# HGRN2 layer: output-gate projection interleaved into the recurrence, with the gate's SiLU rebuilt from Tanh and the weight stream reordered

A Trainium2 kernel in raw Bass, reviewed for correctness before it was run.

## The reference

~~~python
import jax, jax.numpy as jnp
from jax import lax
import numpy as np
D_MODEL = 1024
BATCH = 1
SEQ = 512
DEPTH = 2
N_MIXERS = 2
NORM_EPS = 1e-6
MLA_HEADS = 8
MLA_Q_LORA = 384
MLA_KV_LORA = 256
MLA_NOPE = 128
MLA_ROPE = 64
MLA_V = 128
ROPE_THETA = 10000.0
ATTN_QBLOCK = 128
HG_HEADS = 8
HG_DK = D_MODEL // HG_HEADS
HG_DV = D_MODEL // HG_HEADS
HG_CHUNK = 64
PEER_HEADS = 8
PEER_NKEYS = 128
PEER_EXPERTS = PEER_NKEYS * PEER_NKEYS
PEER_QDIM = 256
PEER_HALF = PEER_QDIM // 2
PEER_TOPK = 16
PEER_TBLOCK = 128
kernel_name = 'hybrid_mla_hgrn2_peer'
def _rmsnorm(x, g):
    xf = x.astype(jnp.float32)
    y = xf * lax.rsqrt(jnp.mean(xf * xf, axis=-1, keepdims=True) + NORM_EPS)
    return (y * g.astype(jnp.float32)).astype(x.dtype)
def _rope_tables(positions):
    inv = ROPE_THETA ** (-jnp.arange(0, MLA_ROPE, 2, dtype=jnp.float32) / MLA_ROPE)
    ang = positions.astype(jnp.float32)[..., None] * inv
    return jnp.cos(ang), jnp.sin(ang)
def _rope(x, cos, sin):
    x1, x2 = jnp.split(x.astype(jnp.float32), 2, axis=-1)
    return jnp.concatenate([x1 * cos - x2 * sin, x2 * cos + x1 * sin], axis=-1).astype(x.dtype)
def _mla(h, cos, sin, w_in, q_norm, w_q_up, kv_norm, w_kv_up, w_out):
    B, S, _ = h.shape
    z = h @ w_in
    c_q = z[..., :MLA_Q_LORA]
    c_kv = z[..., MLA_Q_LORA:MLA_Q_LORA + MLA_KV_LORA]
    k_rope = _rope(z[..., MLA_Q_LORA + MLA_KV_LORA:], cos, sin)
    q = (_rmsnorm(c_q, q_norm) @ w_q_up).reshape(B, S, MLA_HEADS, MLA_NOPE + MLA_ROPE)
    q_nope = q[..., :MLA_NOPE]
    q_rope = _rope(q[..., MLA_NOPE:], cos[:, :, None], sin[:, :, None])
    kv = (_rmsnorm(c_kv, kv_norm) @ w_kv_up).reshape(B, S, MLA_HEADS, MLA_NOPE + MLA_V)
    k_nope = kv[..., :MLA_NOPE]
    v = kv[..., MLA_NOPE:]
    scale = (MLA_NOPE + MLA_ROPE) ** -0.5
    nb = S // ATTN_QBLOCK
    qn_b = (q_nope * scale).reshape(B, nb, ATTN_QBLOCK, MLA_HEADS, MLA_NOPE).swapaxes(0, 1)
    qr_b = (q_rope * scale).reshape(B, nb, ATTN_QBLOCK, MLA_HEADS, MLA_ROPE).swapaxes(0, 1)
    starts = jnp.arange(nb, dtype=jnp.int32) * ATTN_QBLOCK
    kpos = jnp.arange(S, dtype=jnp.int32)
    def block(args):
        qn, qr, start = args
        s = (jnp.einsum('bqhd,bkhd->bhqk', qn, k_nope)
             + jnp.einsum('bqhr,bkr->bhqk', qr, k_rope)).astype(jnp.float32)
        qpos = start + jnp.arange(ATTN_QBLOCK, dtype=jnp.int32)
        mask = kpos[None, :] <= qpos[:, None]
        s = jnp.where(mask, s, -jnp.inf)
        p = jax.nn.softmax(s, axis=-1).astype(v.dtype)
        return jnp.einsum('bhqk,bkhd->bqhd', p, v)
    o = lax.map(block, (qn_b, qr_b, starts))
    o = o.swapaxes(0, 1).reshape(B, S, MLA_HEADS * MLA_V)
    return o @ w_out
def _hgrn2(h, lb, w_in, out_norm, w_out):
    B, S, _ = h.shape
    F = HG_HEADS * HG_DK
    E = HG_HEADS * HG_DV
    z = h @ w_in
    q_pre = z[..., :F]
    f_pre = z[..., F:2 * F]
    i_in = z[..., 2 * F:2 * F + E]
    g_pre = z[..., 2 * F + E:]
    f = lb + (1.0 - lb) * jax.nn.sigmoid(f_pre.astype(jnp.float32))
    log_f = jnp.log(f)
    k = 1.0 - f
    q = jax.nn.silu(q_pre.astype(jnp.float32))
    v = i_in.astype(jnp.float32)
    nc = S // HG_CHUNK
    def chunks(t, d):
        return t.reshape(B, nc, HG_CHUNK, HG_HEADS, d).transpose(1, 0, 3, 2, 4)
    causal = jnp.tril(jnp.ones((HG_CHUNK, HG_CHUNK), dtype=bool))[:, :, None]
    def step(state, inp):
        qc, kc, vc, lfc = inp
        b = jnp.cumsum(lfc, axis=2)
        o_inter = jnp.einsum('bhtd,bhde->bhte', qc * jnp.exp(b), state)
        diff = b[:, :, :, None, :] - b[:, :, None, :, :]
        decay = jnp.where(causal, jnp.exp(jnp.where(causal, diff, 0.0)), 0.0)
        a = jnp.einsum('bhtd,bhsd,bhtsd->bhts', qc, kc, decay)
        o_intra = jnp.einsum('bhts,bhse->bhte', a, vc)
        b_last = b[:, :, -1:, :]
        state = (jnp.exp(b_last[:, :, 0, :])[..., None] * state
                 + jnp.einsum('bhsd,bhse->bhde', kc * jnp.exp(b_last - b), vc))
        return state, o_inter + o_intra
    state0 = jnp.zeros((B, HG_HEADS, HG_DK, HG_DV), jnp.float32)
    _, o = lax.scan(step, state0, (chunks(q, HG_DK), chunks(k, HG_DK), chunks(v, HG_DV), chunks(log_f, HG_DK)))
    o = o.transpose(1, 0, 3, 2, 4).reshape(B, S, HG_HEADS, HG_DV)
    o = o * lax.rsqrt(jnp.mean(o * o, axis=-1, keepdims=True) + NORM_EPS)
    o = o.reshape(B, S, E) * out_norm.astype(jnp.float32) * jax.nn.silu(g_pre.astype(jnp.float32))
    return o.astype(h.dtype) @ w_out
def _peer(h, w_q, sub_keys, u, v):
    B, S, D = h.shape
    xb = h.reshape(B * S // PEER_TBLOCK, PEER_TBLOCK, D)
    def block(xt):
        q = (xt @ w_q).reshape(PEER_TBLOCK, PEER_HEADS, 2, PEER_HALF)
        s = jnp.einsum('thpd,hpnd->thpn', q, sub_keys).astype(jnp.float32)
        s1, i1 = lax.top_k(s[:, :, 0], PEER_TOPK)
        s2, i2 = lax.top_k(s[:, :, 1], PEER_TOPK)
        cand = (s1[..., :, None] + s2[..., None, :]).reshape(PEER_TBLOCK, PEER_HEADS, PEER_TOPK * PEER_TOPK)
        cidx = (i1[..., :, None] * PEER_NKEYS + i2[..., None, :]).reshape(PEER_TBLOCK, PEER_HEADS, PEER_TOPK * PEER_TOPK)
        top, pos = lax.top_k(cand, PEER_TOPK)
        eidx = jnp.take_along_axis(cidx, pos, axis=-1)
        gates = jax.nn.softmax(top, axis=-1)
        act = jax.nn.gelu(jnp.einsum('td,thkd->thk', xt, u[eidx]).astype(jnp.float32), approximate=False)
        return jnp.einsum('thk,thkd->td', (gates * act).astype(xt.dtype), v[eidx])
    return lax.map(block, xb).reshape(B, S, D)
def setup_inputs(seed: int = 0) -> dict:
    key = jax.random.key(seed)
    ks = jax.random.split(key, 20)
    n_a = (DEPTH + N_MIXERS - 1) // N_MIXERS
    n_b = DEPTH // N_MIXERS
    F = HG_HEADS * HG_DK
    E = HG_HEADS * HG_DV
    def nrm(k, shape, scale):
        return jax.random.normal(k, shape, jnp.float32) * scale
    def gain(k, shape):
        return 1.0 + 0.02 * jax.random.normal(k, shape, jnp.float32)
    return {
        'x': nrm(ks[0], (BATCH, SEQ, D_MODEL), 1.0),
        'positions': jnp.broadcast_to(jnp.arange(SEQ, dtype=jnp.int32), (BATCH, SEQ)),
        'ln_mix': gain(ks[1], (DEPTH, D_MODEL)),
        'ln_ffn': gain(ks[2], (DEPTH, D_MODEL)),
        'ln_final': gain(ks[3], (D_MODEL,)),
        'mla_w_in': nrm(ks[4], (n_a, D_MODEL, MLA_Q_LORA + MLA_KV_LORA + MLA_ROPE), D_MODEL ** -0.5),
        'mla_q_norm': gain(ks[5], (n_a, MLA_Q_LORA)),
        'mla_w_q_up': nrm(ks[6], (n_a, MLA_Q_LORA, MLA_HEADS * (MLA_NOPE + MLA_ROPE)), MLA_Q_LORA ** -0.5),
        'mla_kv_norm': gain(ks[7], (n_a, MLA_KV_LORA)),
        'mla_w_kv_up': nrm(ks[8], (n_a, MLA_KV_LORA, MLA_HEADS * (MLA_NOPE + MLA_V)), MLA_KV_LORA ** -0.5),
        'mla_w_out': nrm(ks[9], (n_a, MLA_HEADS * MLA_V, D_MODEL), (MLA_HEADS * MLA_V) ** -0.5),
        'hg_w_in': nrm(ks[10], (n_b, D_MODEL, 2 * F + 2 * E), D_MODEL ** -0.5),
        'hg_lb': nrm(ks[11], (DEPTH, F), 0.5),
        'hg_out_norm': gain(ks[12], (n_b, E)),
        'hg_w_out': nrm(ks[13], (n_b, E, D_MODEL), E ** -0.5),
        'peer_w_q': nrm(ks[14], (DEPTH, D_MODEL, PEER_HEADS * PEER_QDIM), D_MODEL ** -0.5),
        'peer_sub_keys': nrm(ks[15], (DEPTH, PEER_HEADS, 2, PEER_NKEYS, PEER_HALF), PEER_HALF ** -0.5),
        'peer_u': nrm(ks[16], (DEPTH, PEER_EXPERTS, D_MODEL), D_MODEL ** -0.5),
        'peer_v': nrm(ks[17], (DEPTH, PEER_EXPERTS, D_MODEL), (PEER_HEADS * PEER_TOPK) ** -0.5),
    }
def reference(x, positions, ln_mix, ln_ffn, ln_final, mla_w_in, mla_q_norm, mla_w_q_up, mla_kv_norm,
              mla_w_kv_up, mla_w_out, hg_w_in, hg_lb, hg_out_norm, hg_w_out, peer_w_q, peer_sub_keys,
              peer_u, peer_v):
    cos, sin = _rope_tables(positions)
    p = jax.nn.softmax(hg_lb.astype(jnp.float32), axis=0)
    lb_all = jnp.cumsum(p, axis=0) - p[0:1]
    h = x
    for i in range(DEPTH):
        j = i // N_MIXERS
        hn = _rmsnorm(h, ln_mix[i])
        if i % N_MIXERS == 0:
            h = h + _mla(hn, cos, sin, mla_w_in[j], mla_q_norm[j], mla_w_q_up[j], mla_kv_norm[j],
                         mla_w_kv_up[j], mla_w_out[j])
        else:
            h = h + _hgrn2(hn, lb_all[i], hg_w_in[j], hg_out_norm[j], hg_w_out[j])
        h = h + _peer(_rmsnorm(h, ln_ffn[i]), peer_w_q[i], peer_sub_keys[i], peer_u[i], peer_v[i])
    return _rmsnorm(h, ln_final)
_drawn_inputs = setup_inputs
def setup_inputs(seed=0):
    import zlib
    import numpy as np
    out = dict(_drawn_inputs(seed))
    spreads = {}
    factors = {'ln_mix': 3.158,
     'ln_ffn': 41.147,
     'ln_final': 9.027,
     'mla_q_norm': 8.0,
     'mla_kv_norm': 8.0,
     'hg_out_norm': 18.052}
    for name, (base, spread) in spreads.items():
        noise = np.random.default_rng([zlib.crc32(name.encode()), seed]).standard_normal(out[name].shape)
        drawn = base * np.exp(spread * noise) if base else spread * noise
        out[name] = __import__('jax').numpy.asarray(drawn.astype(out[name].dtype))
    for name, factor in factors.items():
        out[name] = (out[name] * factor).astype(out[name].dtype)
    return out
~~~

## The kernel before

This version passed the check below.

Parts that the change does not touch are left out, as marked.

~~~python
from contextlib import ExitStack
import numpy as np
import concourse.bass as bass
from concourse import mybir
ALU = mybir.AluOpType
ACT = mybir.ActivationFunctionType
AX = mybir.AxisListType
F32 = mybir.dt.float32
F32R = mybir.dt.float32r
BF16 = mybir.dt.bfloat16
F16 = mybir.dt.float16
I32 = mybir.dt.int32
U32 = mybir.dt.uint32
P = 128
SEQ, DM = 512, 1024
TT = SEQ // P
KC = DM // P
HEADS = 8
EPS = 1e-6
Q_LORA, KV_LORA, NOPE, ROPE = 384, 256, 128, 64
QC, VC = Q_LORA // P, KV_LORA // P
ATT_SCALE = float(NOPE + ROPE) ** -0.5
THETA = 10000.0
NKEYS, TOPK = 128, 16
HK = HEADS * TOPK
AHEAD = 3
LEVELS = 7
STAIRS = 8 * TOPK + 8
LOWEST = -3.0e38
SMALLEST_F = 2.0 ** -63
INV_2PI = 1.0 / (2.0 * np.pi)
ROUNDER = 12582912.0
TWO_PI = [6.28125, 0.0019350051879882812]
TWO_PI.append(2.0 * np.pi - TWO_PI[0] - TWO_PI[1])
PI_BELOW = 3.1415925
RING = 4
APART = 2
AFTER_VALUES = (TT - 1, *range(TT - 1))
GF = 4
GG = NKEYS // GF
DENSE_T = TT - 1
D = DENSE_T * P
FAR = TT - 1
QUADS = D // 4
HALF_QUADS = 8
HALF_TOK = 4 * HALF_QUADS
HALVES = QUADS // HALF_QUADS
ROWS = 6
EARLY_ROWS = 4
FIRST_GATHER = 12
FIRST_DVE_LOW = 36
ROUTES_AT = 38
FIRST_QUAD, END_QUAD = 41, 118
STREAM = [("z", 7), ("q_up", 6), ("k_up", 2), ("v_up", 2), ("mla_out", 8),
          ("pq0", 16), ("u0", NKEYS), ("v0", NKEYS),
          ("hg_q", 8), ("hg_f", 8), ("hg_g", 8), ("hg_i", 8), ("hg_out", 8),
          ("pq1", 16), ("u1", NKEYS), ("v1", NKEYS)]
BASE, N_TILES = {}, 0
for _name, _n in STREAM:
    BASE[_name] = N_TILES
    N_TILES += _n
C_ID, C_ONE, C_IOTA, C_CAUSAL, C_INV, C_SGN, C_COLS = 0, 128, 256, 384, 512, 513, 514
G_NAMES = [("mix0", KC), ("ffn0", KC), ("mix1", KC), ("ffn1", KC), ("q", QC), ("kv", VC), ("out", KC),
           ("lb0", KC), ("lb1", KC)]
G_AT, G_COLS = {}, 0
for _name, _n in G_NAMES:
    G_AT[_name] = G_COLS
    G_COLS += _n
ARENA = 26304
M_LEVEL, M_IOTA, M_PAIR, M_COLS = SEQ, SEQ + 8 * P, SEQ + 9 * P, SEQ + 9 * P + 2 * TOPK
GATE_UNIT = 4096.0
def quads_before(tile):
    return QUADS * min(max(tile - FIRST_QUAD, 0), END_QUAD - FIRST_QUAD) // (END_QUAD - FIRST_QUAD)
def dots_before(tile):
    first = FIRST_DVE_LOW - RING + 1
    return HK * min(max(tile - first, 0), NKEYS - first) // (NKEYS - first)
def dots_done_by(count):
    return next(t for t in range(NKEYS) if dots_before(t + 1) >= count)
def low_by_dve(n):
    return any(BASE[f"u{k}"] + FIRST_DVE_LOW <= n < BASE[f"v{k}"] + NKEYS for k in range(2))
def lows_before(n):
    return sum(not low_by_dve(k) for k in range(n)), sum(low_by_dve(k) for k in range(n))
class Banks:
    def __init__(self):
        self.bank, self.before, self.ready, self.frees = {}, {}, {}, {}
        self.signals = 0
        self.count = {"act": 0, "dve": 0, "exp": 0, "state": 0, "kd": 0, "sum": 0, "spread": 0}
        self.turn, self.last = {}, {}
    def add(self, key, frees, tile=None, banks=tuple(range(8))):
        n = self.turn.get(banks, 0)
        self.turn[banks] = n + 1
        bank = self.bank[key] = banks[n % len(banks)]
        self.before[key] = self.last.get(bank)
        self.last[bank] = key
        if tile is None:
            self.signals += 1
            self.ready[key] = ("ps_ready", self.signals)
        else:
            self.ready[key] = ("tile_used", tile + 1)
        self.count[frees] += 1
        self.frees[key] = (frees, self.count[frees])
SPREAD_AT = {(5, 6): 0, (6, 3): 1, (6, 6): 2, (7, 3): 3}
ROOTS = [(0, 4), (4, 7), (7, 8)]
def recurrence():
    for n in range(8 * HEADS + 2):
        h, p = divmod(n, 8)
        if n < 8 * HEADS:
            if p == 1:
                yield "kd", h, 0
            yield "a", h, p
            if p == 2:
                yield "st", h, 0
            if (h, p) in SPREAD_AT:
                yield "spread", SPREAD_AT[h, p], 0
        if n >= 2 and (n - 2) % 8 == 7:
            yield "values", (n - 2) // 8, 0
            yield "ho", (n - 2) // 8, 0
        if n % 8 == 0 and n >= 16:
            yield "hss", n // 8 - 2, 0
    yield "spread", 4, 0
    yield "project", 0, 0
    yield "hss", HEADS - 1, 0
    yield "spread", 5, 0
    yield "spread", 6, 0
    yield "project", 2, 0
    yield "spread", 7, 0
def plan():
    b = Banks()
    def norm(k):
        for c in range(KC):
            b.add(("xT", k, c), "dve")
    def eight(name, last_tile, frees, banks=tuple(range(8))):
        for n in range(8):
            b.add((name, n), frees, last_tile if n == 7 else None, banks)
# ... lines 135 to 147 left out
    for n in range(4 * HEADS + AHEAD + 1):
# ... lines 149 to 152 left out
        if n > AHEAD and (n - AHEAD) % 4 == 0:
            b.add(("o", (n - AHEAD) // 4 - 1), "dve", None, (6, 7))
    eight("mla_out", BASE["mla_out"] + 7, "dve")
    def peer(layer):
        norm(2 * layer + 1)
# ... lines 158 to 162 left out
        for n in range(2 * DENSE_T):
            b.add((f"v{layer}", n), "dve", BASE[f"v{layer}"] + NKEYS - 1 if n == 2 * DENSE_T - 1 else None,
                  (4, 5, 6, 7, 0, 1))
    peer(0)
    norm(2)
    for n in range(8):
        b.add(("hg_q", n), "act", BASE["hg_q"] + n)
    for n in range(8):
        b.add(("hg_f", n), "act", BASE["hg_f"] + n)
    for n in range(8):
        b.add(("hg_g", n), "act", BASE["hg_g"] + n)
    eight("hg_i", BASE["hg_i"] + 7, "act", (2, 3, 0, 1, 4, 5, 6, 7))
    for what, h, p in recurrence():
        if what == "a":
            b.add(("a", h, p), "dve", None, (0, 1))
        elif what not in ("values", "project"):
            b.add((what, h), *{"spread": ("spread", None, (4,)), "kd": ("kd", None, (4,)), "st": ("state", None, (5,)),
                               "ho": ("act", None, (6, 7)), "hss": ("sum", None, (5,))}[what])
    eight("hg_out", BASE["hg_out"] + 7, "dve", (0, 1, 2, 3, 6, 7, 5, 4))
    peer(1)
    return b
def model(nc, x, pos, consts, masks, gains, fgain, frows, mla_t, hg_t, pq_t, keys_t, u_t, u_rows, v_t, out):
    jobs = plan()
    ctx = ExitStack()
    with ctx:
        def sb(name, shape, dt=F32):
            return ctx.enter_context(nc.sbuf_tensor(name, shape, dt))
        sems = {}
        def sem(name):
            if name not in sems:
                sems[name] = ctx.enter_context(nc.semaphore(name))
            return sems[name]
        acts_dram = nc.dram_tensor("acts_dram", [NKEYS, P, D], F32, kind="Internal").ap()
        gates_dram = nc.dram_tensor("gates_dram", [GG, P, HALVES, GF, HALF_TOK], F32, kind="Internal").ap()
        PS = ctx.enter_context(nc.psum_tensor("PS", [P, 8, 512], F32))
# ... lines 198 to 267 left out
        row = [cut(22176 + DM * n, DM) for n in range(EARLY_ROWS)]
        row += [cut(11264 + DM * n, DM) for n in range(ROWS - EARLY_ROWS)]
        gk, gq, gb, gg_, gv = (cut(4096 * n, HEADS, SEQ) for n in range(5))
        def keys_and_queries(h, m):
            both = arena[:, h * SEQ:h * SEQ + SEQ]
# ... lines 273 to 277 left out
        kdec, kdT = cut(R0 + 3072, SEQ), cut(R0 + 3584, TT, P)
        a_sb = cut(R0 + 4096, 2, SEQ)
        state = cut(R0 + 5120, 3, P)
        lbt = cut(26272, 4, KC)
        mean_sq, root_sq, rstd = (cut(25984 + 32 * n, HEADS, TT) for n in range(3))
        spread_by = gb[:, 0:2, :].rearrange("p n (c t) -> p n c t", t=P)
        final_gain = cut(0, DM)
        final = cut(1024, TT, DM)
        ps_ready, tile_used = sem("ps_ready"), sem("tile_used")
        freed = {who: sem(f"{who}_freed") for who in ("act", "dve", "exp", "state", "kd", "sum", "spread")}
        hi_ready, pool_low, dve_low = sem("hi_ready"), sem("pool_low"), sem("dve_low")
        landed = [sem(f"landed{n}") for n in range(RING)]
        x_in = [sem(f"x_in{t}") for t in range(TT)]
        act_stored = [sem(f"act_stored{n}") for n in range(RING)]
        act_loaded = [sem(f"act_loaded{n}") for n in range(RING)]
        gate_stored = [sem(f"gate_stored{n}") for n in range(2)]
        gate_loaded = [sem(f"gate_loaded{n}") for n in range(2)]
        row_in = [sem(f"row_in{n}") for n in range(ROWS)]
        gelu_done = sem("gelu_done")
# ... lines 297 to 299 left out
        def tile_order(k):
            return AFTER_VALUES if k in (2, 4) else tuple(range(TT))
        def chunked(ap):
            return ap.rearrange("p (c t) -> p c t", t=P)
        def PSb(key):
            return PS[:, jobs.bank[key], :]
        def ready(eng, key):
            name, count = jobs.ready[key]
            eng.wait_ge(sem(name), count)
        def free(ins, key):
            return ins.then_inc(freed[jobs.frees[key][0]], 1)
        def was_freed(eng, key):
            frees, count = jobs.frees[key]
            eng.wait_ge(freed[frees], count)
        def wait_low(eng, n):
            by_pool, by_dve = lows_before(n)
# ... lines 316 to 344 left out
        def _(sp):
            def load_tile(n, src, slot):
                if n >= RING:
                    wait_low(sp, n - RING)
                sp.dma_start(w_raw[:, slot, :], src).then_inc(landed[slot], 16)
            def load_range(name, count, first=0):
                tiles = blocks[name]
                for k in range(first, first + count):
# ... lines 353 to 355 left out
            sp.dma_start(const[:, :], consts).then_inc(sem("const_in"), 16)
            sp.dma_start(gain[:, :], gains).then_inc(sem("gain_in"), 16)
            load_range("z", 2)
            sp.dma_start(posi, pos.partition_broadcast(P)).then_inc(sem("pos_in"), 16)
# ... lines 360 to 418 left out
        def _(pool):
            def lows(first, end):
                for n in range(first, end):
                    pool.wait_ge(hi_ready, n + 1)
                    pool.tensor_tensor(w_lo[:, n % RING, :], w_raw[:, n % RING, :], f32(w_hi[:, n % RING, :]),
                                       ALU.subtract).then_inc(pool_low, 1)
            def gather(layer, first, end):
                for k in range(first, end):
                    if k >= ROWS:
# ... lines 428 to 442 left out
            def take_diff(n):
# ... lines 444 to 447 left out
                if k == 0:
                    b4 = chunked(gb[:, h, :])
                    ins = pool.tensor_tensor(chunked(d), b4[:, :, P - 1:P].broadcast_to([P, TT, P]), b4,
                                             ALU.subtract)
                else:
                    m = P >> k
                    bb = gb[:, h, :].rearrange("p (b m) -> p b m", m=2 * m)
                    ins = pool.tensor_tensor(d.rearrange("p (b m) -> p b m", m=2 * m), bb,
                                             bb[:, :, m - 1:m].broadcast_to([P, SEQ // (2 * m), 2 * m]),
                                             ALU.subtract)
                ins.then_inc(sem("level_diff"), 1)
            lows(0, BASE["u0"] + FIRST_GATHER)
            gathers(0)
            lows(BASE["hg_q"], BASE["hg_i"] + 8)
            pool.wait_ge(sem("cumulated"), HEADS)
            for n in range(8 * HEADS):
                take_diff(n)
                if n in range(11, 11 + 2 * RING, 2):
                    lows(BASE["hg_out"] + (n - 11) // 2, BASE["hg_out"] + (n - 11) // 2 + 1)
            lows(BASE["hg_out"] + RING, BASE["u1"] + FIRST_GATHER)
            gathers(1)
        @block.scalar
        def _(act):
            step = [0]
            def chain(ins):
                step[0] += 1
                ins.then_inc(sem("act_step"), 1)
                act.wait_ge(sem("act_step"), step[0])
            def high(n, slot, lap):
                act.wait_ge(landed[slot], lap * 16 + 16)
                if n >= RING:
                    act.wait_ge(tile_used, n - (RING - 1))
                act.activation(w_hi[:, slot, :], w_raw[:, slot, :], ACT.Copy).then_inc(hi_ready, 1)
            def next_high(n):
                if n + RING < N_TILES:
                    high(n + RING, n % RING, (n + RING) // RING)
# ... lines 484 to 498 left out
            def norm(k, last_tile=None):
# ... lines 500 to 507 left out
                for c in range(KC):
                    g = G_AT[["mix0", "ffn0", "mix1", "ffn1"][k]] + c
                    ready(act, ("xT", k, c))
                    act.activation(x_hi[:, c, :], PSb(("xT", k, c)), ACT.Copy,
                                   scale=gain[:, g:g + 1]).then_inc(sem("x_high"), 1)
            norm(0)
            for n in range(2):
# ... lines 515 to 527 left out
            for m in range(5):
                act.wait_ge(sem("latent"), m + 1)
                act.activation(x_hi[:, m, :], zT[:, m, :], ACT.Copy).then_inc(sem("latent_high"), 1)
            for m in range(16):
                if m < 8:
# ... lines 533 to 556 left out
            def head_high(h):
                ready(act, ("o", h))
                act.activation(x_hi[:, h, :], PSb(("o", h)), ACT.Copy).then_inc(sem("o_high"), 1)
            for n in range(AHEAD):
                exponent(n)
# ... lines 562 to 578 left out
            def experts(layer):
# ... lines 580 to 605 left out
                def move_gates(q):
# ... lines 607 to 610 left out
                    act.activation(
                        gate_st[:, h % 2].rearrange("p g f t -> p (g f) t")[:, :, 4 * k:4 * k + 4],
                        PS[:, 4 + q % 4, :].rearrange("p (t e) -> p e t", t=4),
                        ACT.Copy, scale=1.0 / GATE_UNIT).then_inc(gate_moved, 1)
                def far_gelu_of(b):
                    part = slice(b * HK // 4, (b + 1) * HK // 4)
                    act.wait_ge(sem("dotted"), HK * layer + (b + 1) * HK // 4)
                    act.activation(far_gelu[:, part], far_act[:, part], ACT.Gelu).then_inc(sem("far_gelu"), 1)
                def product_high(c):
                    act.wait_ge(sem("product_made"), NKEYS * layer + c + 1)
# ... lines 621 to 627 left out
                for s in range(2 * NKEYS):
# ... lines 629 to 635 left out
                    if s < 2 * NKEYS - APART:
                        next_high(bu + s)
                    for b in range(4):
                        if s == dots_done_by((b + 1) * HK // 4) + 1:
# ... lines 640 to 643 left out
            norm(2, BASE["v0"] + NKEYS - 1)
            for n in range(8):
                ready(act, ("hg_q", n))
                free(act.activation(gq[:, n, :], PSb(("hg_q", n)), ACT.Silu), ("hg_q", n))
                next_high(BASE["hg_q"] + n)
            for n in range(8):
                ready(act, ("hg_f", n))
                ins = free(act.activation(gb[:, n, :], PSb(("hg_f", n)), ACT.Sigmoid), ("hg_f", n))
                next_high(BASE["hg_f"] + n)
            for n in range(8):
                ready(act, ("hg_g", n))
                free(act.activation(gg_[:, n, :], PSb(("hg_g", n)), ACT.Silu), ("hg_g", n))
                next_high(BASE["hg_g"] + n)
            for h in range(HEADS):
                act.wait_ge(sem("forget"), h + 1)
                if h >= 2:
                    act.wait_ge(sem("cumulated"), h - 1)
                act.activation(diff[:, h % 2, :], gb[:, h, :], ACT.Ln).then_inc(sem("forget_log"), 1)
                if h % 2:
                    next_high(BASE["hg_i"] + h // 2)
            def values_out(n):
                ready(act, ("hg_i", n))
                free(act.activation(vrec[:, n // 2, (n % 2) * 512:(n % 2) * 512 + 512],
                                    PSb(("hg_i", n)), ACT.Copy), ("hg_i", n))
            def decay(h):
                act.wait_ge(sem("cumulated"), h + 1)
                if h >= 2:
                    was_freed(act, ("st", h - 2))
                    act.wait_ge(sem("q_decayed"), h - 1)
                act.activation(e_all[:, h % 2, :], gb[:, h, :], ACT.Exp).then_inc(sem("decay"), 1)
# ... lines 674 to 686 left out
            def head_out(h):
                ready(act, ("ho", h))
                act.activation(gk[:, h, :], PSb(("ho", h)), ACT.Square).then_inc(sem("head_sq"), 1)
                free(act.activation(gq[:, h, :], PSb(("ho", h)), ACT.Copy), ("ho", h))
            def roots(b):
# ... lines 692 to 702 left out
            def gated_high(h):
                act.wait_ge(sem("gated"), h + 1)
                act.activation(x_hi[:, h, :], gq[:, h, :], ACT.Copy).then_inc(sem("gated_high"), 1)
            for n in range(2):
                values_out(n)
            was_freed(act, ("hg_i", 1))
            decay(0)
            for n in range(2):
# ... lines 711 to 713 left out
            for h in range(HEADS):
                if h >= 1:
                    decay(h)
                for k in range(8):
                    if 8 * h + k >= 2:
                        level_exp(8 * h + k)
                    if k == 2:
                        ready(act, ("kd", h))
                        free(act.activation(kdT.rearrange("p a b -> p (a b)"), PSb(("kd", h)), ACT.Copy),
                             ("kd", h))
                    if k == 3 and h >= 1:
                        head_out(h - 1)
                    if h == 1 and k % 2 == 0:
                        next_high(BASE["hg_i"] + 4 + k // 2)
                    if (h, k) == (5, 2):
                        roots(0)
                    if (h, k) in ((5, 4), (6, 1), (6, 4), (7, 1)):
                        diagonal({(5, 4): 0, (6, 1): 1, (6, 4): 2, (7, 1): 3}[h, k], 0)
                    if (h, k) in ((6, 1), (6, 6), (7, 1), (7, 6)):
                        gated_high({(6, 1): 0, (6, 6): 1, (7, 1): 2, (7, 6): 3}[h, k])
            roots(1)
            diagonal(4, 1)
            diagonal(5, 1)
            head_out(HEADS - 1)
# ... lines 738 to 744 left out
            for n in range(8 - APART):
                next_high(BASE["hg_out"] + n)
            experts(1)
            rstd_of_resid(4)
        @block.vector
        def _(dve):
# ... lines 751 to 766 left out
            def scale_rows(k, i):
                t = tile_order(k)[i]
                reciprocal_root(k, i)
                dve.tensor_scalar(scaled[:, t, :], resid[:, t, :], stat[:, t:t + 1], None, ALU.mult)\
                   .then_inc(sem("scaled"), 1)
            def norm(k, name=None, scale=scale_rows):
                for i in range(TT + 2):
                    if name is not None and i < TT:
# ... lines 775 to 781 left out
                for c in range(KC):
                    g = G_AT[["mix0", "ffn0", "mix1", "ffn1"][k]] + c
                    dve.wait_ge(sem("x_high"), KC * k + c + 1)
                    free(dve.scalar_tensor_tensor(x_lo[:, c, :], PSb(("xT", k, c)), gain[:, g:g + 1],
                                                  f32(x_hi[:, c, :]), ALU.mult, ALU.subtract),
                         ("xT", k, c))
            def add_to_resid(name, t):
                if name in ("v0", "v1") and t == FAR:
                    dve.wait_ge(sem("far_added"), HK * (1 if name == "v0" else 2))
                    dve.sem_inc(sem("resid_done"), 1)
                    return
# ... lines 793 to 871 left out
            dve.tensor_tensor(lbt[:, 2, :], gain[:, G_AT["lb0"]:G_AT["lb0"] + KC],
                              gain[:, G_AT["lb1"]:G_AT["lb1"] + KC], ALU.max).then_inc(sem("bound"), 1)
            dve.wait_ge(sem("bound"), 1)
            both = gain[:, G_AT["lb0"]:G_AT["lb0"] + 2 * KC].rearrange("p (s k) -> p s k", s=2)
# ... lines 876 to 948 left out
            def experts(layer):
# ... lines 950 to 1033 left out
                def product_low(c):
                    dve.wait_ge(sem("product_high"), NKEYS * layer + c + 1)
                    dve.tensor_tensor(product_at(x_lo, c), product[:, c % RING, :].rearrange("p (t n) -> p t n", n=P),
                                      product_at(f32(x_hi), c), ALU.subtract).then_inc(sem("product_low"), 1)
                octet = 0
                for s in range(FIRST_DVE_LOW - RING + 1, 2 * NKEYS):
                    if s == ROUTES_AT - 4:
                        gates()
                    if s == ROUTES_AT + 1:
                        routes()
                    while octet < QUADS // 2 and 2 * octet < quads_before(s + 2):
                        make_onehots(octet)
                        octet += 1
# ... lines 1047 to 1052 left out
                    for b in range(4):
                        if s == dots_done_by((b + 1) * HK // 4) + 3:
                            far_weights(b)
                    if s >= NKEYS:
                        far_add(s - NKEYS)
                    if s + RING - 1 < 2 * NKEYS:
                        low(bu + s + RING - 1)
            experts(0)
            norm(2, "v0")
            for h in range(HEADS):
                was_freed(dve, ("hg_f", h))
                chain(dve.tensor_scalar(gb[:, h, :], gb[:, h, :], lbt[:, 3, h:h + 1], lbt[:, 1, h:h + 1],
                                        ALU.mult, ALU.add))
                chain(dve.tensor_scalar(gk[:, h, :], gb[:, h, :], -1.0, 1.0, ALU.mult, ALU.add))
                dve.tensor_scalar(gb[:, h, :], gb[:, h, :], SMALLEST_F, None, ALU.max)\
                   .then_inc(sem("forget"), 1)
            dve.wait_ge(sem("mask_in"), 16)
            for h in range(HEADS):
                dve.wait_ge(sem("forget_log"), h + 1)
# ... lines 1072 to 1088 left out
            def mask_level(n):
# ... lines 1090 to 1104 left out
                where = where.rearrange("p (b m) -> p b m", m=m).unsqueeze(1).broadcast_to([P, TT, blocks, m])
                free(dve.copy_predicated(kept, where, given), ("a", h, p))
            def states(h):
                ready(dve, ("st", h))
                st = PSb(("st", h))
                if h >= 1:
                    ready(dve, ("ho", h - 1))
                chain(dve.tensor_copy(state[:, 0, :], st[:, 0:P]))
                for c in (1, 2):
                    ins = dve.scalar_tensor_tensor(state[:, c, :], state[:, c - 1, :],
                                                   e_all[:, h % 2, c * P + P - 1:c * P + P],
                                                   st[:, c * P:(c + 1) * P], ALU.mult, ALU.add)
                    chain(ins) if c == 1 else free(ins, ("st", h))
            def gate_head(h):
                was_freed(dve, ("ho", h))
                was_freed(dve, ("hg_g", h))
                g = G_AT["out"] + h
                dve.scalar_tensor_tensor(gq[:, h, :], gq[:, h, :], gain[:, g:g + 1], gg_[:, h, :],
                                         ALU.mult, ALU.mult).then_inc(sem("head_gain"), 1)
            def head_mean(h):
                ready(dve, ("hss", h))
                free(dve.tensor_scalar(mean_sq[:, h, :], PSb(("hss", h))[:, 0:TT], 1.0 / P, EPS, ALU.mult, ALU.add),
                     ("hss", h))
            def head_rstd(b):
                first, last = ROOTS[b]
                dve.wait_ge(sem("head_root"), b + 1)
                dve.reciprocal(rstd[:, first:last, :], root_sq[:, first:last, :]).then_inc(sem("head_rstd"), 1)
            def gated(h):
                ready(dve, ("spread", h))
                dve.wait_ge(sem("head_gain"), h + 1)
                free(dve.tensor_tensor(gq[:, h, :], gq[:, h, :], PSb(("spread", h)), ALU.mult), ("spread", h))
                was_freed(dve, ("spread", h))
                dve.sem_inc(sem("gated"), 1)
            def gated_low(h):
                dve.wait_ge(sem("gated_high"), h + 1)
                dve.tensor_tensor(x_lo[:, h, :], gq[:, h, :], f32(x_hi[:, h, :]), ALU.subtract)\
                   .then_inc(sem("gated_low"), 1)
            for n in range(8 * HEADS):
                h, k = divmod(n, 8)
                scale_level(n)
                if n >= 2:
                    mask_level(n - 2)
                if k == 1 and h >= 2:
                    head_mean(h - 2)
                if k == 4 and h >= 1:
                    gate_head(h - 1)
                if k == 5:
                    dve.wait_ge(sem("decay"), h + 1)
                    states(h)
                if k == 7:
                    dve.wait_ge(sem("level_x"), (h + 1) * LEVELS)
                    dve.tensor_tensor(gq[:, h, :], gq[:, h, :], e_all[:, h % 2, :], ALU.mult)\
                       .then_inc(sem("q_decayed"), 1)
                if (h, k) == (5, 3):
# ... lines 1159 to 1190 left out
        def _(pe):
            def begin(key):
                if jobs.before[key] is not None:
                    was_freed(pe, jobs.before[key])
            def end(mm, key):
                return mm.then_inc(sem(jobs.ready[key][0]), 1)
            def three(ps, wh, wl, xh, xl, start, stop):
                pe.matmul(ps, wh, xh, start=start, stop=False)
                pe.matmul(ps, wh, xl, start=False, stop=False)
# ... lines 1200 to 1259 left out
            projection("z", 6)
            def blocks_of(name, count, kcs, x_at):
                for m in range(count):
                    begin((name, m))
# ... lines 1264 to 1310 left out
            def experts(layer):
# ... lines 1312 to 1331 left out
                def route_rows():
                    for n in range(3):
                        pe.wait_ge(*((sem("routed"), layer + 1) if n < 2 else (sem("gates"), layer + 1)))
                        for t in range(DENSE_T):
                            src = ids[:, n, t, :] if n < 2 else top[:, t].rearrange("p h k -> p (h k)")
                            mm = pe.transpose(PS[:, 4 + n, t * P:(t + 1) * P], src, ident)
                        mm.then_inc(sem("routeT_ps"), 1)
                def spread(q):
                    pe.wait_ge(sem("routeT"), layer + 1)
                    pe.wait_ge(onehots, QUADS // 2 * layer + q // 2 + 1)
# ... lines 1342 to 1363 left out
                for c in range(NKEYS - APART):
                    wait_low(pe, bv + c)
                    pe.wait_ge(sem("product_low"), NKEYS * layer + c + 1)
                    for n in range(2 * DENSE_T):
                        if c == 0 and n == 4:
                            pe.wait_ge(gelu_done, NKEYS * (layer + 1) + 2)
                        mm = value_rows(c, n)
                    mm.then_inc(tile_used, 1)
                for t in range(DENSE_T):
                    for c in range(NKEYS - APART, NKEYS):
                        if t == 0:
                            wait_low(pe, bv + c)
                            pe.wait_ge(sem("product_low"), NKEYS * layer + c + 1)
                        for n in (2 * t, 2 * t + 1):
                            mm = value_rows(c, n)
                        if t == DENSE_T - 1 and c < NKEYS - 1:
                            mm.then_inc(tile_used, 1)
                pe.wait_ge(gelu_done, NKEYS * (layer + 1) + 4)
            experts(0)
            norm(2)
            for name in ("hg_q", "hg_f", "hg_g"):
                for m in range(8):
                    projection(name, m, 2 if name == "hg_q" else None)
            token_major("hg_i", 8, 0, lambda kc: None, APART)
            def upper(ap, p):
                return ap.rearrange("p (b s m) -> p b s m", s=2, m=P >> p)[:, :, 1]
            for what, h, p in recurrence():
                if what == "kd":
                    begin(("kd", h))
                    pe.wait_ge(sem("k_decayed"), h + 1)
                    for c in range(TT):
                        mm = pe.transpose(PSb(("kd", h))[:, c * P:(c + 1) * P], kdec[:, c * P:(c + 1) * P],
                                          ident)
                    end(mm, ("kd", h))
                elif what == "a":
                    begin(("a", h, p))
                    x = h * LEVELS + p - 1
                    if p:
# ... lines 1402 to 1412 left out
                elif what == "st":
# ... lines 1414 to 1417 left out
                    for c in range(TT - 1):
                        mm = pe.matmul(PSb(("st", h))[:, c * P:(c + 1) * P], kdT[:, c, :],
                                       vrec[:, c, h * P:(h + 1) * P], start=True, stop=True)
                    end(mm, ("st", h))
                elif what == "hss":
                    begin(("hss", h))
                    pe.wait_ge(sem("head_sq"), h + 1)
                    for c in range(TT):
                        mm = pe.matmul(PSb(("hss", h))[:, c:c + 1], gk[:, h, c * P:(c + 1) * P], ones[:, 0:1],
                                       start=True, stop=True)
                    end(mm, ("hss", h))
                elif what == "spread":
                    begin(("spread", h))
                    pe.wait_ge(sem("diagonal"), h + 1)
                    for c in range(TT):
                        mm = pe.matmul(PSb(("spread", h))[:, c * P:(c + 1) * P], ones, spread_by[:, h % 2, c, :],
                                       start=True, stop=True)
                    end(mm, ("spread", h))
                elif what == "project":
                    for kc in (h, h + 1):
                        wait_low(pe, BASE["hg_out"] + kc)
                        pe.wait_ge(sem("gated_low"), kc + 1)
                        for n in range(4):
                            half_row("hg_out", 8, 0, kc, n)
                elif what == "values":
                    begin(("ho", h))
                    was_freed(pe, ("a", h, LEVELS))
                    for c in range(TT):
                        t = slice(c * P, (c + 1) * P)
                        mm = pe.matmul(PSb(("ho", h))[:, t], vrec[:, c, h * P:(h + 1) * P], a_sb[:, h % 2, t],
                                       start=c == 0, stop=False, skip_group_check=True)
                    mm.then_inc(sem("a_used"), 1)
                else:
                    was_freed(pe, ("st", h))
                    pe.wait_ge(sem("q_decayed"), h + 1)
                    for c in range(1, TT):
                        t = slice(c * P, (c + 1) * P)
                        mm = pe.matmul(PSb(("ho", h))[:, t], state[:, c - 1, :], gq[:, h, t], start=False,
                                       stop=c == TT - 1, skip_group_check=True)
                    end(mm, ("ho", h))
            for kc in range(4):
                for n in range(4, 8):
                    mm = half_row("hg_out", 8, 0, kc, n)
                mm.then_inc(tile_used, 1)
            token_major("hg_out", 8, 0, lambda kc: pe.wait_ge(sem("gated_low"), kc + 1), APART, 4)
            experts(1)
def _constants():
# ... lines 1465 to 1483 left out
    return c, (m.view(np.uint32) >> 16).astype(np.uint16)
def _across_tiles(w):
    n = w.shape[1]
    return w.reshape(KC, P, n // P, P).transpose(2, 1, 0, 3).reshape(n // P, P, KC * P)
# ... lines 1488 to 1493 left out
def kernel(**inputs):
# ... lines 1495 to 1497 left out
    a = {k: np.asarray(v) for k, v in inputs.items()}
    cat = np.concatenate
    w_in = a["mla_w_in"][0]
    r = w_in[:, Q_LORA + KV_LORA:]
    swap = cat([r[:, ROPE // 2:], r[:, :ROPE // 2]], 1)
    z = cat([w_in[:, :Q_LORA + KV_LORA], r, r, swap, swap], 1)
    q_up = a["mla_w_q_up"][0].reshape(Q_LORA, HEADS, NOPE + ROPE)
    qr = q_up[:, :, NOPE:]
    qs = cat([qr[:, :, ROPE // 2:], qr[:, :, :ROPE // 2]], 2)
    q_all = cat([q_up[:, :, :NOPE].reshape(Q_LORA, -1), qr.reshape(Q_LORA, -1), qs.reshape(Q_LORA, -1)], 1)
    kv_up = a["mla_w_kv_up"][0].reshape(KV_LORA, HEADS, 2 * P)
    mla_t = cat([_across_tiles(z), _block_tiles(q_all), _block_tiles(kv_up[:, :, :P].reshape(KV_LORA, -1)),
                 kv_up[:, :, P:].reshape(VC, P, DM), a["mla_w_out"][0].reshape(8, P, DM)], 0)
    hg = a["hg_w_in"][0]
    hg_t = cat([_across_tiles(hg[:, :2 * DM]), _across_tiles(hg[:, 3 * DM:]),
                hg[:, 2 * DM:3 * DM].reshape(8, P, DM), a["hg_w_out"][0].reshape(8, P, DM)], 0)
    pq_t = np.stack([_across_tiles(w) for w in a["peer_w_q"]])
    keys = a["peer_sub_keys"].reshape(2, 16, NKEYS, P).transpose(0, 3, 1, 2)
    u_t = a["peer_u"].reshape(2, NKEYS, NKEYS, KC, P).transpose(0, 1, 4, 3, 2).reshape(2, NKEYS, P, DM)
    u_rows = a["peer_u"].reshape(2 * NKEYS * NKEYS, DM)
    v_t = a["peer_v"].reshape(2, NKEYS, NKEYS, DM)
    gains = cat([_columns(g) for g in (a["ln_mix"][0], a["ln_ffn"][0], a["ln_mix"][1], a["ln_ffn"][1],
                                       a["mla_q_norm"][0], a["mla_kv_norm"][0], a["hg_out_norm"][0],
                                       a["hg_lb"][0], a["hg_lb"][1])], 1)
    consts, masks = _constants()
    arrays = {
        "x": a["x"][0], "pos": a["positions"], "consts": consts, "masks": masks, "gains": gains,
        "fgain": a["ln_final"][None], "frows": a["ln_ffn"], "mla_t": mla_t, "hg_t": hg_t, "pq_t": pq_t, "keys_t": keys,
        "u_t": u_t, "u_rows": u_rows, "v_t": v_t,
    }
    arrays = {f"in_{k}": np.ascontiguousarray(v) for k, v in arrays.items()}
    nc = _bacc.Bacc("TRN2", target_bir_lowering=False, num_devices=1)
    args = [nc.dram_tensor(k, v.shape, _mybir.dt.from_np(v.dtype), kind="ExternalInput").ap()
            for k, v in arrays.items()]
    args.append(nc.dram_tensor("out_0", (SEQ, DM), _mybir.dt.float32, kind="ExternalOutput").ap())
# ... lines 1533 to 1536 left out
~~~

## The change

The output-gate projection `hg_g` no longer runs as a block before the recurrence. Its eight weight tiles are streamed after `hg_i`, and PE issues their matmuls a few at a time between the recurrence's own matmuls, accumulating in PSUM bank 6. ScalarE evaluates `tanh(z/2)`, which shares a table set with Exp, VectorE forms `(tanh + 1) * z`, and the missing factor 0.5 is folded once into the `out` gain. The weight ring's high and low splits are spread over the recurrence steps to match.

~~~diff
--- before.py
+++ after.py
@@ -52,9 +52,9 @@
 ROUTES_AT = 38
 FIRST_QUAD, END_QUAD = 41, 118
 STREAM = [("z", 7), ("q_up", 6), ("k_up", 2), ("v_up", 2), ("mla_out", 8),
           ("pq0", 16), ("u0", NKEYS), ("v0", NKEYS),
-          ("hg_q", 8), ("hg_f", 8), ("hg_g", 8), ("hg_i", 8), ("hg_out", 8),
+          ("hg_q", 8), ("hg_f", 8), ("hg_i", 8), ("hg_g", 8), ("hg_out", 8),
           ("pq1", 16), ("u1", NKEYS), ("v1", NKEYS)]
 BASE, N_TILES = {}, 0
 for _name, _n in STREAM:
     BASE[_name] = N_TILES
@@ -83,9 +83,9 @@
 class Banks:
     def __init__(self):
         self.bank, self.before, self.ready, self.frees = {}, {}, {}, {}
         self.signals = 0
-        self.count = {"act": 0, "dve": 0, "exp": 0, "state": 0, "kd": 0, "sum": 0, "spread": 0}
+        self.count = {"act": 0, "dve": 0, "exp": 0, "state": 0, "kd": 0, "sum": 0, "spread": 0, "gate": 0}
         self.turn, self.last = {}, {}
     def add(self, key, frees, tile=None, banks=tuple(range(8))):
         n = self.turn.get(banks, 0)
         self.turn[banks] = n + 1
@@ -100,9 +100,18 @@
         self.count[frees] += 1
         self.frees[key] = (frees, self.count[frees])
 SPREAD_AT = {(5, 6): 0, (6, 3): 1, (6, 6): 2, (7, 3): 3}
 ROOTS = [(0, 4), (4, 7), (7, 8)]
+def gate_parts(h, p):
+    n = 8 * h + p
+    return 2 if 4 <= n < 6 * HEADS - 2 and (n - 4) % 6 < 4 else 0
+def gate_finished(n):
+    return n // 6 if n % 6 == 3 and n // 6 < HEADS else None
 def recurrence():
+    part = 0
+    while part < KC:
+        yield "gate", 0, part
+        part += 1
     for n in range(8 * HEADS + 2):
         h, p = divmod(n, 8)
         if n < 8 * HEADS:
             if p == 1:
@@ -111,8 +120,11 @@
             if p == 2:
                 yield "st", h, 0
             if (h, p) in SPREAD_AT:
                 yield "spread", SPREAD_AT[h, p], 0
+            for k in range(gate_parts(h, p)):
+                yield "gate", part // KC, part % KC
+                part += 1
         if n >= 2 and (n - 2) % 8 == 7:
             yield "values", (n - 2) // 8, 0
             yield "ho", (n - 2) // 8, 0
         if n % 8 == 0 and n >= 16:
@@ -168,17 +180,18 @@
     for n in range(8):
         b.add(("hg_q", n), "act", BASE["hg_q"] + n)
     for n in range(8):
         b.add(("hg_f", n), "act", BASE["hg_f"] + n)
-    for n in range(8):
-        b.add(("hg_g", n), "act", BASE["hg_g"] + n)
-    eight("hg_i", BASE["hg_i"] + 7, "act", (2, 3, 0, 1, 4, 5, 6, 7))
+    eight("hg_i", BASE["hg_i"] + 7, "act", (2, 3, 6, 0, 1, 4, 5, 7))
     for what, h, p in recurrence():
         if what == "a":
             b.add(("a", h, p), "dve", None, (0, 1))
+        elif what == "gate":
+            if p == 0:
+                b.add(("hg_g", h), "gate", BASE["hg_g"] + h, (6,))
         elif what not in ("values", "project"):
             b.add((what, h), *{"spread": ("spread", None, (4,)), "kd": ("kd", None, (4,)), "st": ("state", None, (5,)),
-                               "ho": ("act", None, (6, 7)), "hss": ("sum", None, (5,))}[what])
+                               "ho": ("act", None, (7,)), "hss": ("sum", None, (5,))}[what])
     eight("hg_out", BASE["hg_out"] + 7, "dve", (0, 1, 2, 3, 6, 7, 5, 4))
     peer(1)
     return b
 def model(nc, x, pos, consts, masks, gains, fgain, frows, mla_t, hg_t, pq_t, keys_t, u_t, u_rows, v_t, out):
@@ -283,9 +296,9 @@
         spread_by = gb[:, 0:2, :].rearrange("p n (c t) -> p n c t", t=P)
         final_gain = cut(0, DM)
         final = cut(1024, TT, DM)
         ps_ready, tile_used = sem("ps_ready"), sem("tile_used")
-        freed = {who: sem(f"{who}_freed") for who in ("act", "dve", "exp", "state", "kd", "sum", "spread")}
+        freed = {who: sem(f"{who}_freed") for who in ("act", "dve", "exp", "state", "kd", "sum", "spread", "gate")}
         hi_ready, pool_low, dve_low = sem("hi_ready"), sem("pool_low"), sem("dve_low")
         landed = [sem(f"landed{n}") for n in range(RING)]
         x_in = [sem(f"x_in{t}") for t in range(TT)]
         act_stored = [sem(f"act_stored{n}") for n in range(RING)]
@@ -457,14 +470,16 @@
                                              ALU.subtract)
                 ins.then_inc(sem("level_diff"), 1)
             lows(0, BASE["u0"] + FIRST_GATHER)
             gathers(0)
-            lows(BASE["hg_q"], BASE["hg_i"] + 8)
+            lows(BASE["hg_q"], BASE["hg_g"] + 2)
             pool.wait_ge(sem("cumulated"), HEADS)
             for n in range(8 * HEADS):
                 take_diff(n)
-                if n in range(11, 11 + 2 * RING, 2):
-                    lows(BASE["hg_out"] + (n - 11) // 2, BASE["hg_out"] + (n - 11) // 2 + 1)
+                if n in (6, 9, 11):
+                    lows(BASE["hg_g"] + n // 3, BASE["hg_g"] + n // 3 + 1) if n < 11 else                         lows(BASE["hg_g"] + RING, BASE["hg_g"] + RING + 1)
+                elif n >= 14 and n % 6 == 2 and (n - 8) // 6 < HEADS:
+                    lows(BASE["hg_g"] + RING + (n - 8) // 6, BASE["hg_g"] + RING + (n - 8) // 6 + 1)
             lows(BASE["hg_out"] + RING, BASE["u1"] + FIRST_GATHER)
             gathers(1)
         @block.scalar
         def _(act):
@@ -649,19 +664,21 @@
             for n in range(8):
                 ready(act, ("hg_f", n))
                 ins = free(act.activation(gb[:, n, :], PSb(("hg_f", n)), ACT.Sigmoid), ("hg_f", n))
                 next_high(BASE["hg_f"] + n)
-            for n in range(8):
-                ready(act, ("hg_g", n))
-                free(act.activation(gg_[:, n, :], PSb(("hg_g", n)), ACT.Silu), ("hg_g", n))
-                next_high(BASE["hg_g"] + n)
             for h in range(HEADS):
                 act.wait_ge(sem("forget"), h + 1)
                 if h >= 2:
                     act.wait_ge(sem("cumulated"), h - 1)
                 act.activation(diff[:, h % 2, :], gb[:, h, :], ACT.Ln).then_inc(sem("forget_log"), 1)
                 if h % 2:
                     next_high(BASE["hg_i"] + h // 2)
+            next_high(BASE["hg_i"] + 4)
+            next_high(BASE["hg_i"] + 5)
+            def gate_tanh(h):
+                ready(act, ("hg_g", h))
+                act.activation(gg_[:, h, :], PSb(("hg_g", h)), ACT.Tanh, scale=0.5).then_inc(sem("gate_tanh"), 1)
+                next_high(BASE["hg_g"] + h)
             def values_out(n):
                 ready(act, ("hg_i", n))
                 free(act.activation(vrec[:, n // 2, (n % 2) * 512:(n % 2) * 512 + 512],
                                     PSb(("hg_i", n)), ACT.Copy), ("hg_i", n))
@@ -722,10 +739,12 @@
                         free(act.activation(kdT.rearrange("p a b -> p (a b)"), PSb(("kd", h)), ACT.Copy),
                              ("kd", h))
                     if k == 3 and h >= 1:
                         head_out(h - 1)
-                    if h == 1 and k % 2 == 0:
+                    if (h, k) in ((0, 4), (0, 6)):
                         next_high(BASE["hg_i"] + 4 + k // 2)
+                    if gate_finished(8 * h + k) is not None:
+                        gate_tanh(gate_finished(8 * h + k))
                     if (h, k) == (5, 2):
                         roots(0)
                     if (h, k) in ((5, 4), (6, 1), (6, 4), (7, 1)):
                         diagonal({(5, 4): 0, (6, 1): 1, (6, 4): 2, (7, 1): 3}[h, k], 0)
@@ -1058,8 +1077,10 @@
                     if s + RING - 1 < 2 * NKEYS:
                         low(bu + s + RING - 1)
             experts(0)
             norm(2, "v0")
+            out_gain = gain[:, G_AT["out"]:G_AT["out"] + HEADS]
+            chain(dve.tensor_scalar(out_gain, out_gain, 0.5, None, ALU.mult))
             for h in range(HEADS):
                 was_freed(dve, ("hg_f", h))
                 chain(dve.tensor_scalar(gb[:, h, :], gb[:, h, :], lbt[:, 3, h:h + 1], lbt[:, 1, h:h + 1],
                                         ALU.mult, ALU.add))
@@ -1120,8 +1141,12 @@
                 was_freed(dve, ("hg_g", h))
                 g = G_AT["out"] + h
                 dve.scalar_tensor_tensor(gq[:, h, :], gq[:, h, :], gain[:, g:g + 1], gg_[:, h, :],
                                          ALU.mult, ALU.mult).then_inc(sem("head_gain"), 1)
+            def gate_silu(h):
+                dve.wait_ge(sem("gate_tanh"), h + 1)
+                free(dve.scalar_tensor_tensor(gg_[:, h, :], gg_[:, h, :], 1.0, PSb(("hg_g", h)), ALU.add, ALU.mult),
+                     ("hg_g", h))
             def head_mean(h):
                 ready(dve, ("hss", h))
                 free(dve.tensor_scalar(mean_sq[:, h, :], PSb(("hss", h))[:, 0:TT], 1.0 / P, EPS, ALU.mult, ALU.add),
                      ("hss", h))
@@ -1145,8 +1170,10 @@
                 if n >= 2:
                     mask_level(n - 2)
                 if k == 1 and h >= 2:
                     head_mean(h - 2)
+                if gate_finished(n) is not None:
+                    gate_silu(gate_finished(n))
                 if k == 4 and h >= 1:
                     gate_head(h - 1)
                 if k == 5:
                     dve.wait_ge(sem("decay"), h + 1)
@@ -1380,9 +1407,9 @@
                             mm.then_inc(tile_used, 1)
                 pe.wait_ge(gelu_done, NKEYS * (layer + 1) + 4)
             experts(0)
             norm(2)
-            for name in ("hg_q", "hg_f", "hg_g"):
+            for name in ("hg_q", "hg_f"):
                 for m in range(8):
                     projection(name, m, 2 if name == "hg_q" else None)
             token_major("hg_i", 8, 0, lambda kc: None, APART)
             def upper(ap, p):
@@ -1432,8 +1459,18 @@
                     for c in range(TT):
                         mm = pe.matmul(PSb(("spread", h))[:, c * P:(c + 1) * P], ones, spread_by[:, h % 2, c, :],
                                        start=True, stop=True)
                     end(mm, ("spread", h))
+                elif what == "gate":
+                    n = BASE["hg_g"] + h
+                    w = slice(p * P, (p + 1) * P)
+                    if p == 0:
+                        wait_low(pe, n)
+                        begin(("hg_g", h))
+                    mm = three(PSb(("hg_g", h)), w_hi[:, n % RING, w], w_lo[:, n % RING, w], x_hi[:, p, :],
+                               x_lo[:, p, :], p == 0, p == KC - 1)
+                    if p == KC - 1:
+                        end(mm, ("hg_g", h))
                 elif what == "project":
                     for kc in (h, h + 1):
                         wait_low(pe, BASE["hg_out"] + kc)
                         pe.wait_ge(sem("gated_low"), kc + 1)
@@ -1508,10 +1545,10 @@
     kv_up = a["mla_w_kv_up"][0].reshape(KV_LORA, HEADS, 2 * P)
     mla_t = cat([_across_tiles(z), _block_tiles(q_all), _block_tiles(kv_up[:, :, :P].reshape(KV_LORA, -1)),
                  kv_up[:, :, P:].reshape(VC, P, DM), a["mla_w_out"][0].reshape(8, P, DM)], 0)
     hg = a["hg_w_in"][0]
-    hg_t = cat([_across_tiles(hg[:, :2 * DM]), _across_tiles(hg[:, 3 * DM:]),
-                hg[:, 2 * DM:3 * DM].reshape(8, P, DM), a["hg_w_out"][0].reshape(8, P, DM)], 0)
+    hg_t = cat([_across_tiles(hg[:, :2 * DM]), hg[:, 2 * DM:3 * DM].reshape(8, P, DM),
+                _across_tiles(hg[:, 3 * DM:]), a["hg_w_out"][0].reshape(8, P, DM)], 0)
     pq_t = np.stack([_across_tiles(w) for w in a["peer_w_q"]])
     keys = a["peer_sub_keys"].reshape(2, 16, NKEYS, P).transpose(0, 3, 1, 2)
     u_t = a["peer_u"].reshape(2, NKEYS, NKEYS, KC, P).transpose(0, 1, 4, 3, 2).reshape(2, NKEYS, P, DM)
     u_rows = a["peer_u"].reshape(2 * NKEYS * NKEYS, DM)
~~~

## The check

The check is the build for the chip, then a run in the instruction-level simulator with its race detector on. The run must end, and the outputs must be finite and agree with the reference within bounds. The ways it can end:

A. it passes
B. a data race: two accesses to the same memory (SBUF, PSUM or DRAM) that nothing orders, a PSUM bank conflict among them
C. a semaphore race: a wait that different increments can meet, or an increment or clear that is not ordered with a wait and can change what the wait sees
D. deadlock or hang: instructions wait on each other for ever, whether the build finds the cycle, the simulator stops, or the run times out
E. NaN or inf turns up in an output or on the way
F. wrong values: finite, but they differ from the reference by more than the check allows
G. a read of memory that was never written or still holds another tile's data, or an access out of bounds
H. the build refuses the kernel: no space, an operand or instruction that the hardware rules do not allow, or a check of the builder such as low-precision accumulation
I. the chip stops the program with an error

## The review, before the run

Let I, G and O be the bases of `hg_i`, `hg_g` and `hg_out`, with G = I+8 and O = G+8. Slots repeat every RING = 4 tiles.

**Checked and found safe**
- Gate parts: 8 come up front. Then n = 4..45 holds seven periods of 4×2 parts, so the total is 64. Gate k (k ≥ 1) ends on PE at n = 6k+1, and its tanh comes at n = 6k+3.
- `tile_used` stays in tile order: `hg_i`, then one `end(mm, ("hg_g", h))` per gate, then `hg_out`.
- Bank 6: PE writes and ACT reads after `ready`. DVE reads after `gate_tanh` and signals `gate_freed`, and the next `begin` waits for that. The first gate follows `("hg_i", 2)`, and `("hg_out", 4)` follows `("hg_g", 7)`.
- `ho` on bank 7 alone: `values` h at n = 8h+9 needs `head_out(h-1)` at n = 8h+3.
- `x_hi` and `x_lo`: the last gate matmul is at n = 43. ACT waits for it in `gate_tanh(7)` at n = 45, before `gated_high(0)` at n = 49. `gated_low` follows `gated_high`.
- `gate_head` waits for `gate_freed`, so it sees the finished `gg_`. The algebra is right: silu(z) = 0.5·z·(1 + tanh(z/2)).
- The `out` gain is halved once, in a chained instruction. The `hg_t` host order matches STREAM. The SP load list is not shown and is assumed to follow STREAM.
- Start-up closes: high(G) and high(G+1) need only tiles I+4 and I+5 used. `token_major` releases those one by one.
- The Pool lows cover G+2..O+3 once each, at n = 6, 9, 11, 14, 20, 26, 32, 38, 44 and 50. No cycle shows.

**Least trusted: the order of `hi_ready` increments**

`hi_ready` is one count. Pool's `pool.wait_ge(hi_ready, n + 1)` means "tile n's high is written" only if ACT issues the highs in tile order.

ACT's new order is as follows:
- Before the loop, `next_high(BASE["hg_i"] + 4)` and `+ 5` give highs G and G+1. The count is then G+2.
- At n = 3, `gate_finished(3)` is 0, so `gate_tanh(0)` runs. It ends with `next_high(BASE["hg_g"] + h)`, which is high(G+4). The count becomes G+3.
- At n = 4, `next_high(BASE["hg_i"] + 4 + k // 2)` is high(G+2). The count becomes G+4.
- At n = 6 comes high(G+3). The count becomes G+5.

Nothing holds high(G+4) back. Its slot was released by gate 0, and its load needs only low(G), which is done early.

Pool's low of G+2 comes after `take_diff(6)` and waits for `hi_ready >= G+3`. The increment that meets this is high(G+4), which writes another slot. Pool then reads `w_hi[:, (G+2) % RING, :]`, which ACT writes only later in its program.

The only other path is through the two-slot `diff` ring. `take_diff(6)` presumably waits for the scaling of level 4, hence for `level_exp(4)`. ACT issues high(G+2) after `level_exp(4)`, so that path does not cover it.

Timing probably hides the fault. The high takes about 1 µs, while scaling plus `take_diff` takes longer, so the values may be right. No semaphore orders ACT's write and Pool's read, however.

The same hole reaches `w_raw`. SP loads G+6 over that slot after low(G+2), which no longer proves that ACT finished reading it.

G+3's low, at Pool n = 9, is rescued by `level_exp(7)`, which follows high(G+3). From G+4 on the counts agree again.

The increments come from one engine in a fixed order, so this is an unordered memory access rather than an ambiguous wait. A detector that follows which increment met the wait reports it. One that merges everything signalled so far could miss it.

Chances: A 18%, B 66%, C 5%, D 4%, E 1%, F 3%, G 1%, H 2%, I 0%.

Forecast: B

## The result

The version failed with a data race.

~~~text
RaceCondition: Single-core race (core 0)
READ(w_hi) without proper synchronization with prior op WRITE(w_hi) which is Activation instruction #917, but this READ is only synchronized with Activation instructions through #916.
Prior Instruction I-7803 : ACT Activation wait:S[tile_used]>=320 out=[dt.float32r@w_hi_set+3072:[[4096, 128], [1, 1024]]] in=[dt.float32@w_raw_set+3072:[[4096, 128], [1, 1024]], 0, 1, 0] func=ActivationFunctionType.Copy  update:S[hi_ready]++1
Current Instruction I-3982 :  PL TensorTensor wait:S[hi_ready]>=324 out=[dt.float32r@w_lo_set+3072:[[4096, 128], [1, 1024]]] in=[dt.float32@w_raw_set+3072:[[4096, 128], [1, 1024]], dt.float32@w_hi_set+3072:[[4096, 128], [1, 1024]]] op=AluOpType.subtract  update:S[pool_low]++1
~~~

## The repair

A later version passed the same check. Against the failing version:

~~~diff
--- before.py
+++ after.py
@@ -734,20 +734,20 @@
                 for k in range(8):
                     if 8 * h + k >= 2:
                         level_exp(8 * h + k)
                     if k == 2:
                         ready(act, ("kd", h))
                         free(act.activation(kdT.rearrange("p a b -> p (a b)"), PSb(("kd", h)), ACT.Copy),
                              ("kd", h))
                     if k == 3 and h >= 1:
                         head_out(h - 1)
-                    if (h, k) in ((0, 4), (0, 6)):
-                        next_high(BASE["hg_i"] + 4 + k // 2)
+                    if (h, k) in ((0, 2), (0, 3)):
+                        next_high(BASE["hg_i"] + 4 + k)
                     if gate_finished(8 * h + k) is not None:
                         gate_tanh(gate_finished(8 * h + k))
                     if (h, k) == (5, 2):
                         roots(0)
                     if (h, k) in ((5, 4), (6, 1), (6, 4), (7, 1)):
                         diagonal({(5, 4): 0, (6, 1): 1, (6, 4): 2, (7, 1): 3}[h, k], 0)
                     if (h, k) in ((6, 1), (6, 6), (7, 1), (7, 6)):
                         gated_high({(6, 1): 0, (6, 6): 1, (7, 1): 2, (7, 6): 3}[h, k])
             roots(1)
~~~

## Why

**The fault.** ACT issues the high parts of three weight tiles out of tile order, while Pool identifies a tile by the value of one count. `high` signals with `.then_inc(hi_ready, 1)`, which does not say which tile was written. Pool's `lows` uses `pool.wait_ge(hi_ready, n + 1)`, which means "tile n's high is written" only if the highs are issued in the order 0, 1, 2 and so on.

**Tile numbers.** Summing the new `STREAM` gives `BASE["hg_i"]` = 313 and `BASE["hg_g"]` = 321.

The changed ACT code issues the highs around the start of the recurrence like this:
- `next_high(BASE["hg_i"] + 4)` and `+ 5` give tiles 321 and 322, so the count reaches 323.
- At step (0, 3), `gate_finished(3)` is 0 and `gate_tanh(0)` runs. Its last line, `next_high(BASE["hg_g"] + h)`, issues tile 325. The count becomes 324.
- At (0, 4), after `level_exp(4)`, `next_high(BASE["hg_i"] + 4 + k // 2)` is `next_high(319)`, which issues tile 323. The count becomes 325.
- At (0, 6) tile 324 follows, and the count becomes 326.

Pool takes the low of tile 323 after `take_diff(6)`, through `lows(BASE["hg_g"] + n // 3, ...)` with n = 6. It waits for 324, which tile 325's high already meets. It then reads slot 323 % 4 = 3, which ACT may still be writing.

**The tool's message.** It fits on every number. The write waits for `S[tile_used]>=320`, which is 323 - 3. The read waits for `S[hi_ready]>=324`, which is 323 + 1. Both use offset 3072, which is slot 3 of 1024 elements.

The read is synchronized "only … through #916" and the write is #917. That agrees with a second path through the `diff` ring that covers ACT up to `level_exp(4)`, directly in front of the high. The bodies of `level_exp` and `scale_level` are left out, so this last step is likely but not proved.

**The repair.** Two lines change. The condition becomes `if (h, k) in ((0, 2), (0, 3)):` and the index becomes `next_high(BASE["hg_i"] + 4 + k)`. The tiles are the same: k = 2 gives `next_high(319)`, tile 323, and k = 3 gives `next_high(320)`, tile 324.

Both are now issued before tile 325, because in step (0, 3) this `if` stands above the `gate_tanh` call. The order is 321, 322, 323, 324, 325, and each count again names its tile. The index had to change with the condition, since `k // 2` would have given tile 322 for k = 2 and again for k = 3.

This is a cure. ACT's write of tile 323 is now the increment that brings `hi_ready` to 324, so Pool's wait orders the pair. SP's reload of the `w_raw` slot after `wait_low` is covered again too.

Nothing else in the change differs between the failing and the passing version. The bank moves, `gate_parts`, the Tanh form of SiLU, the halved `out` gain and Pool's new schedule of lows all stay, so none of them needed repair.

**Not settled.** The message names one race. It does not show whether tile 324's low, or SP's reload, would also have been reported, or whether the values were wrong.

## On a chip

It can do harm: the overview page of the Trainium skill says that engines run independently and that unsynchronized access to the same memory is a real hazard, so Pool could subtract the slot's previous contents and leave a wrong `w_lo` for a gate tile. Pool runs `take_diff(6)` in front of the read, and by the likely path above that step follows ACT's `level_exp(4)`, so the timing may often hide it; no run on a chip is shown.

## The review in hindsight

The forecast was right, and it named the very pair that the tool reported. The deciding step was to write out ACT's sequence of highs with the count after each one: "It ends with `next_high(BASE["hg_g"] + h)`, which is high(G+4). The count becomes G+3." Set beside Pool's wait for G+3, this showed that another tile's increment meets the wait.

The review then looked for a second path that might order the pair. It judged, with the waits of `take_diff` left out of the listing, that the two-slot `diff` ring reaches only `level_exp(4)`, one instruction too early. The message's #916 and #917 agree with that.

It also separated this from an ambiguous wait: one engine increments in a fixed order, so the letter is B and not C. Its doubt that a detector "that merges everything signalled so far could miss it" did not come true. No real flaw in the review shows.

## What to carry to other kernels

When one semaphore counts items and a consumer waits for "n + 1", the count names an item only if the producer issues the items in index order. After moving producer calls to other places in a loop, write out the sequence of indices together with the count after each, and compare it with every consumer's threshold. Calls hidden at the end of a helper, such as a prefetch, belong in that list. A wait that is met at the right value can still have been met by the wrong item.
